# A change to a kernel

A Trainium2 kernel in raw Bass for eight cores. Each change is traced through the code before it is run; then its result is given, and at the end why.

## The inputs

From the reference program:

~~~python
D_MODEL = 1024
BATCH = 1
SEQ = 2048
DEPTH = 1
CONV_WIDTH = D_MODEL
CONV_K = 3
MLA_HEADS = 8
QK_NOPE = 128
QK_ROPE = 64
V_HEAD = 128
Q_LORA = 384
KV_LORA = 256
MLA_WIDTH = MLA_HEADS * V_HEAD
ROPE_THETA = 10000.0
Q_BLOCK = 128
EPS = 1e-6
_SEGMENTS = [CONV_WIDTH, CONV_WIDTH, CONV_WIDTH, CONV_WIDTH,
             Q_LORA, KV_LORA, QK_ROPE, MLA_WIDTH,
             D_MODEL, D_MODEL]
N_IN = int(sum(_SEGMENTS))
SPLIT_POINTS = [int(v) for v in np.cumsum(_SEGMENTS)[:-1]]
kernel_name = "hybrid_conv_mla_gated_merge"
_drawn_inputs = setup_inputs
def setup_inputs(seed: int = 0) -> dict:
    key = jax.random.key(seed)
    ks = jax.random.split(key, 20)
    f32 = jnp.float32
    def w(k, shape, fan_in):
        return jax.random.normal(k, shape, f32) * (fan_in ** -0.5)
    def gain(k, shape):
        return 1.0 + 0.01 * jax.random.normal(k, shape, f32)
    x = jax.random.normal(ks[0], (BATCH, SEQ, D_MODEL), f32)
    c = jax.random.normal(ks[1], (BATCH, D_MODEL), f32)
    positions = jnp.broadcast_to(jnp.arange(SEQ, dtype=jnp.int32)[None, :], (BATCH, SEQ))
    return {
        "x": x,
        "c": c,
        "positions": positions,
        "w_ada": w(ks[2], (DEPTH, D_MODEL, 3 * D_MODEL), D_MODEL) * 0.1,
        "b_ada": 0.01 * jax.random.normal(ks[3], (DEPTH, 3 * D_MODEL), f32),
        "g_pre": gain(ks[4], (DEPTH, D_MODEL)),
        "w_in": w(ks[5], (DEPTH, D_MODEL, N_IN), D_MODEL),
        "conv_w": w(ks[6], (DEPTH, CONV_K, CONV_WIDTH), CONV_K),
        "w_conv_out": w(ks[7], (DEPTH, CONV_WIDTH, D_MODEL), CONV_WIDTH),
        "g_q": gain(ks[8], (DEPTH, Q_LORA)),
        "w_uq": w(ks[9], (DEPTH, Q_LORA, MLA_HEADS * (QK_NOPE + QK_ROPE)), Q_LORA),
        "g_kv": gain(ks[10], (DEPTH, KV_LORA)),
        "w_ukv": w(ks[11], (DEPTH, KV_LORA, MLA_HEADS * (QK_NOPE + V_HEAD)), KV_LORA),
        "w_mla_out": w(ks[12], (DEPTH, MLA_WIDTH, D_MODEL), MLA_WIDTH),
        "w_out": w(ks[13], (DEPTH, D_MODEL, D_MODEL), D_MODEL),
        "g_post": gain(ks[14], (DEPTH, D_MODEL)),
    }
def setup_inputs(seed=0):
    import zlib
    import numpy as np
    out = dict(_drawn_inputs(seed))
    spreads = {}
    factors = {'b_ada': 5.474,
     'g_pre': 8.0,
     'g_q': 22.993,
     'w_uq': 6.15,
     'g_kv': 24.445,
     'w_ukv': 3.416,
     'w_mla_out': 3.444,
     'g_post': 64.0}
    for name, (base, spread) in spreads.items():
        noise = np.random.default_rng([zlib.crc32(name.encode()), seed]).standard_normal(out[name].shape)
        drawn = base * np.exp(spread * noise) if base else spread * noise
        out[name] = __import__('jax').numpy.asarray(drawn.astype(out[name].dtype))
    for name, factor in factors.items():
        out[name] = (out[name] * factor).astype(out[name].dtype)
    return out
~~~

## The kernel

This version passes the check below. Parts that the changes do not touch are left out, as marked.

~~~python
from contextlib import ExitStack
import numpy as np
import concourse.bass as bass
from concourse import mybir
CORES = 8
P = 128
SEQ, D = 2048, 1024
KD = D // P
SB = SEQ // P
RUN = P // CORES
OWN = SB * RUN
TB = OWN // P
CONV_K = 3
PAD = CONV_K - 1
HALO = SB * PAD
EXT = OWN + HALO
EXT_AT = [*range(0, EXT - P, P), EXT - P]
HEADS, NOPE, ROPE, VD = 8, 128, 64, 128
HALF = ROPE // 2
Q_LORA, KV_LORA = 384, 256
KQ, KL = Q_LORA // P, KV_LORA // P
KVW = KV_LORA + ROPE
EPS = 1e-6
ROPE_THETA = 10000.0
SCALE = float((NOPE + ROPE) ** -0.5)
MASKED = -3.0e38
CH = 512
# ... lines 28 to 31 left out
ACT = mybir.ActivationFunctionType
ALU = mybir.AluOpType
AX = mybir.AxisListType
C_BADA = 0
C_GPRE = C_BADA + 3 * KD
C_GQ = C_GPRE + KD
C_CONV = C_GQ + KQ
C_GPOST = C_CONV + CONV_K * KD
C_ROW = C_GPOST + KD
N_CST = C_ROW + 1
ROUND = 12582912.0
def _parts(x, bits, n):
    out = []
    for _ in range(n - 1):
        e = np.floor(np.log2(x))
        step = 2.0 ** (e - bits + 1)
        p = np.floor(x / step) * step
        out.append(float(p))
        x = x - p
    return out + [float(np.float32(x))]
TWO_PI = _parts(2.0 * np.pi, 8, 5)
TURN_STEPS = 2 + 2 * len(TWO_PI)
TAB_STEPS = 2 + 2 * TURN_STEPS + 1
TABLE = SB + TB
RAW = 4
RING, RING_F = 3, 5
RING_START = 6
START = RING + RING_START
AHEAD = 2
UNITS = []
TILES = []
FIRST = KQ + 4
H_GROUPS = [(0, 2), (2, 3), (3, 4), (4, 5), (5, 6), (6, 7), (7, 8)]
H_POOL = 7
BY_POOL = (2, 4)
START_LOW = {3: 0, 6: 1, 7: 2, 10: 3, 11: 4, 12: 5, 14: 6}
START_ROOT = 1
R_AT = 128
ADA_RAW = 7
START_LOADS = [("ada", 0), ("ada", 1), ("ada", 2), ("ada", 3), ("w1", 0), ("ada", 4), ("ada", 5), ("w1", 1), ("ada", 6),
               ("ada", 7), ("w1", 2), ("ada", 8), ("ada", 9), ("w1", 3), ("ada", 10), ("ada", 11), ("w1", 4), ("w1", 5),
               ("ada", 12), ("ada", 13), ("w1", 6), ("ada", 14), ("ada", 15), ("w1", 7), ("w1", 8)]
START_PRODUCTS = [(n, k) for n in range(3) for k in range(4)] + [(n, 4) for n in range(3)] + [(3, k) for k in range(5)] \
    + [(n, 5) for n in range(4)] + [(4, k) for k in range(6)] + [(5, k) for k in range(6)] + [(n, 6) for n in range(6)] \
    + [(6, k) for k in range(7)] + [(n, 7) for n in range(FIRST)]
EXTRA = {}
W_TILES = []
def _unit(kind, i, tile=None):
    if tile is not None and tile not in W_TILES:
        W_TILES.append(tile)
        TILES.append(tile)
    UNITS.append((kind, i, W_TILES.index(tile) if tile is not None else None))
def _plan():
# ... lines 85 to 88 left out
    for i in range(KD):
        for kind in "vcbz":
            _unit(kind, i, ("w1", w1))
            w1 += 1
            if (kind, i) == ("c", 1):
                _unit("qss", 0)
            if kind == "z" and i >= 1:
                TILES.append(("stat", 2 * (i - 1)))
                TILES.append(("stat", 2 * (i - 1) + 1))
    for kind in ("ga", "ya", "zz", "gb"):
        for j in range(KD):
            _unit(kind, j, ("w1", w1))
            w1 += 1
            if kind == "ga":
                TILES.append(("gate", j))
            if kind == "ya" and j < 2:
                TILES.append(("stat", SB - 2 + j))
            if kind == "ya" and j in (5, 6):
                _unit("gg", j - 5)
            if kind == "ga" and j in (1, 4, 7):
                _unit("kvb", j // 3)
    def keys(g):
        for a in (KL, *range(KL)):
            _unit("kt", (g, a))
    def queries(kind, half):
        for tb in range(TB):
            _unit(kind, (tb, half), ("qr", half) if kind == "qr" else None)
    for b in range(SB):
        _unit("kv", b, ("xt", b))
        if 4 <= b < SB - 1:
            EXTRA[len(UNITS) - 1] = [(b // 4 - 1, b % 4)]
        if b in (7, 11, 15):
            keys((b - 7) // 4)
        if b in (3, 7, 11, 15):
            for h in (b // 2 - 1, b // 2):
                _unit("q", h, ("uq", h // 2))
        if b in (6, 9):
            queries("qr", b // 8)
# ... lines 127 to 137 left out
KW_BEHIND = [("w1", 20 + 4 * part) for part in range(KL + 1)]
LAST_GATE = [t for t in W_TILES if t[0] == "w1"][-1]
W_FINAL = len(W_TILES)
# ... lines 141 to 143 left out
UNIT_AT = {(kind, i): n for n, (kind, i, _) in enumerate(UNITS)}
TILE_AT = {t: s for s, t in enumerate(TILES)}
W_AT = {t: j for j, t in enumerate(W_TILES)}
LAST_USE = {}
# ... lines 148 to 150 left out
N_UNITS = len(UNITS)
DEEP = 2 * RAW
DEEP_FROM, DEEP_TO = START + RAW, TILE_AT[("w1", KQ + 5 * KD)]
RAW_PLACE, RAW_TURN, RAW_BEFORE = [], [], []
# ... lines 155 to 163 left out
ROTARY = {}
# ... lines 165 to 167 left out
def tile_width(t):
    kind = t[0]
    if kind in ("uq", "qr"):
        return 2 * Q_LORA
    return 1024
def latent_columns(i):
    n = ROPE if i == KL else P
    return slice(i * P, i * P + n), slice(i * D, i * D + KD * n), n
OL_PAIRS = [[], [0], [1], [2, 3]]
OL_EARLY = SB - 2
F_EARLY = 2
A_UNITS = [[0, 1, 2, 3], [4, 5], [6, 7]] + [[b] for b in range(8, SB)]
EXP_AHEAD = 2
CHUNKS, GROUPS = [], []
# ... lines 182 to 191 left out
CHUNK_N, BANK_USE = {}, {}
# ... lines 193 to 198 left out
SCORE_USES = list(_uses)
SEGMENTS = {}
BLOCK_END = {}
# ... lines 202 to 207 left out
GROUP_N = {}
# ... lines 209 to 211 left out
GROUP_END = [max(s for (u, i, _), s in SEGMENTS.items() if GROUP_N[u, i] == n) for n in range(len(GROUP_N))]
# ... lines 213 to 233 left out
STEPS = attention_steps()
TURNS = {s[0:1] + s[1:]: n for n, s in enumerate(x for x in STEPS if x[0] in ("turn", "out"))}
P_LAST = {}
# ... lines 237 to 239 left out
def build(nc, xo, xtok, pos, cst, crow, gkv, invf, hmask, wada, xall, xt, w1, kvw, uq, qr, uk, uv, mo, wo, out):
    with ExitStack() as ctx:
        sem = lambda name: ctx.enter_context(nc.semaphore(name))
        sems = lambda name, n: [sem(f"{name}{i}") for i in range(n)]
        psum = ctx.enter_context(nc.psum_tensor("psum", [P, 8, CH], F32))
        base = (nc.sbuf_base + 63) // 64 * 64
        def at(name, kib, shape, dt=F32):
            return nc.alloc_sbuf_tensor_at(name, [P] + list(shape), dt, offset=base + int(kib * 1024))
        ones = at("ones", 0, [P])
        ident = at("ident", 0.5, [P])
        ident_b = at("ident_b", 1, [P], BF16)
        mask_b = at("mask_b", 1.25, [P], BF16)
        consts = at("consts", 1.5, [N_CST])
        ada = at("ada", 1.8125, [3 * KD])
        a_col = at("a_col", 1.90625, [KD])
        g_col = at("g_col", 1.9375, [KD])
        scale_b = at("scale_b", 2.78125, [KD])
        x_ss = at("x_ss", 1.96875, [SB])
        r_tok = at("r_tok", 2.03125, [SB])
        st_t = at("st_t", 2.09375, [3, SB])
        kv_ss = at("kv_ss", 2.28125, [SB])
        kv_t = at("kv_t", 2.34375, [4, SB])
        o_ss = at("o_ss", 2.59375, [TB, 2])
        o_t = at("o_t", 2.625, [TB, 4])
        half_mask = at("half_mask", 2.65625, [HALO])
        cos_t = at("cos_t", 2.8125, [TABLE, HALF])
        sin_t = at("sin_t", 5.0625, [TABLE, HALF])
        gkv_row = at("gkv_row", 7.3125, [KV_LORA])
        kv_bias = at("kv_bias", 8.3125, [KVW])
        gg = at("gg", 9.5625, [D])
        row_max = at("row_max", 7.3125, [SB, 4])
        row_sum = at("row_sum", 7.5625, [SB, 4])
# ... lines 272 to 275 left out
        R = 13.5625
# ... lines 277 to 317 left out
        lat = at("lat", R + 20, [8, KVW])
# ... lines 319 to 329 left out
        qt_hi = at("qt_hi", R, [KL, SB, HEADS, RUN], F32R)
        qt_lo = at("qt_lo", R + 16, [KL, SB, HEADS, RUN], F32R)
# ... lines 332 to 379 left out
        m_a_d = nc.dram_tensor("m_a_d", (P, KD, OWN), F32)
        zgate_d = nc.dram_tensor("zgate_d", (P, KD, OWN), F32)
        gate_b_d = nc.dram_tensor("gate_b_d", (P, KD, OWN), F32)
# ... lines 383 to 426 left out
        p_full = sem("p_full")
        p_free = sems("p_free", 8)
        u_act = sem("u_act")
# ... lines 430 to 439 left out
        lt_step = sem("lt_step")
        lt_root = sem("lt_root")
        lat_n = sem("lat_n")
# ... lines 443 to 472 left out
        blk = ctx.enter_context(nc.Block())
        def bank(n):
            return psum[:, n % 8, :]
        def wait_free(eng, n):
            eng.wait_ge(p_free[n % 8], n // 8 + 1)
        def free(ins, n):
            ins.then_inc(p_free[n % 8], 1)
        def unit(*key):
            return UNIT_AT[key]
        def w_split(j):
            if RING <= j < START:
                return start_hi[j - RING], start_lo[j - RING]
            if j < W_FINAL:
                slot = j if j < RING else (j - RING_START) % RING
                return w_hi[:, slot, :], w_lo[:, slot, :]
            f = j - W_FINAL
            return f_hi[:, f % RING_F, :], f_lo[:, f % RING_F, :]
        def w_buffer_free(eng, j):
# ... lines 491 to 493 left out
            if j < W_FINAL:
                before = j - RING if j >= START + RING else j - START
                eng.wait_ge(p_full, LAST_USE[before] + 1)
            elif f < 0:
                eng.wait_ge(s_full, len(CHUNK_N))
# ... lines 499 to 504 left out
        def raw_tile(s):
            place = RAW_PLACE[s]
            return raw_a[:, place, :] if place < RAW else raw_b[:, place - RAW, :]
        def tile_in(eng, t):
            if t[0] == "ada":
                eng.wait_ge(ada_in[t[1] % ADA_RAW], 16 * (t[1] // ADA_RAW + 1))
                return ada_raw[t[1] % ADA_RAW][:]
            s = TILE_AT[t]
            eng.wait_ge(raw_in[RAW_PLACE[s]], 16 * (RAW_TURN[s] + 1))
            return raw_tile(s)[:, 0:tile_width(t)]
        def stop_at(n):
            for m in range(n, -1, -1):
                if UNITS[m][2] is not None:
                    j = min(UNITS[m][2] + AHEAD, W_FINAL - 1)
                    if n < FIRST:
                        j = START + min(n, 1)
                    return TILE_AT[W_TILES[j]]
        ACT_UNITS = {}
        for n, (kind, i, _) in enumerate(UNITS):
# ... lines 524 to 526 left out
        def _(sp):
            def load_ada(i):
                if i >= ADA_RAW:
                    before = i - ADA_RAW
                    by_pool = sum(m <= before for m in BY_POOL)
                    if before in BY_POOL:
                        sp.wait_ge(prod_ready, by_pool)
                    else:
                        sp.wait_ge(ada_done, before + 1 - by_pool)
                sp.dma_start(ada_raw[i % ADA_RAW][:], wada[i]).then_inc(ada_in[i % ADA_RAW], 16)
            source = {"gate": wada, "stat": xall, "w1": w1, "xt": xt, "uq": uq, "qr": qr,
                      "uk": uk, "uv": uv, "mo": mo, "wo": wo}
            def load(s):
                kind, i = t = TILES[s]
                if RAW_PLACE[s] >= RAW and RAW_BEFORE[s] is None:
                    for j in (RING, RING + 1):
                        sp.wait_ge(p_full, LAST_USE[j] + 1)
                if RAW_BEFORE[s] is not None:
                    before = TILES[RAW_BEFORE[s]]
# ... lines 546 to 563 left out
            sp.dma_start(inv_f[:], invf.to_broadcast([P, HALF])).then_inc(pos_in, 16)
            sp.dma_start(gkv_row[:], gkv.to_broadcast([P, KV_LORA])).then_inc(pos_in, 16)
            for s, t in enumerate(TILES):
                if s < START:
# ... lines 568 to 574 left out
                if t == LAST_GATE:
                    for j in range(KD):
                        wait_free(sp, unit("ya", j))
                        wait_free(sp, unit("zz", j))
                    sp.dma_start(m_a_d.ap(), m_a[:]).then_inc(ma_out, 16)
                    sp.dma_start(zgate_d.ap(), zgate[:]).then_inc(zg_out, 16)
                if t == ("xt", 4):
                    for j in range(KD):
                        wait_free(sp, unit("gb", j))
                    sp.dma_start(gate_b_d.ap(), gate_b[:]).then_inc(gb_out, 16)
                if t == ("mo", 0):
                    sp.wait_ge(p_full, unit("q", HEADS - 1) + 1)
                    sp.wait_ge(zg_out, 16)
                    sp.dma_start(zgate2[:], zgate_d.ap()).then_inc(zg_in, 16)
# ... lines 589 to 602 left out
            sp.wait_ge(out_done, 16 * 2 * TB)
        def subtract(eng, out_, x, hi):
            return eng.tensor_tensor(out_, x, hi.bitcast(F32), ALU.subtract)
        def latents(heads, late):
            blocks = slice(OL_EARLY, SB) if late else slice(0, OL_EARLY)
            cols = slice(blocks.start * RUN, blocks.stop * RUN)
            return (o_lat[:, :, heads, blocks].rearrange("p a h b r -> p a h (b r)"),
                    ol_hi[:, :, heads, cols], ol_lo[:, :, heads, cols])
        def latents_low(eng, heads, part, signal):
            x, hi, lo = latents(heads, part == HEADS // 2)
            eng.wait_ge(ol_hi_r, part + 1)
            subtract(eng, lo, x, hi).then_inc(signal, 1)
        def two_heads(pair):
            return slice(2 * pair, 2 * pair + 2)
        @blk.gpsimd
        def _(pool):
            pool.memset(ones[:], 1.0).then_inc(ready, 1)
            pool.memset(ident[:], 0.0).then_inc(ready, 1)
            pool.memset(ident_b[:], 0.0).then_inc(ready, 1)
            pool.wait_ge(ready, 3)
# ... lines 623 to 651 left out
            def key_turn(g):
# ... lines 653 to 659 left out
                for b in range(4):
                    wait_free(pool, unit("kv", 4 * g + b))
                if g >= 1:
                    pool.wait_ge(key_turned, g)
# ... lines 664 to 668 left out
                if g >= 2:
                    pool.wait_ge(p_full, unit("kt", (g - 2, KL)) + 1)
                for d in range(2):
                    pool.tensor_tensor(k_rope[:, g % 2, :, d * ROPE:d * ROPE + HALF], rt_k[:, 0], rt_k[:, 1], ALU.subtract)
# ... lines 673 to 675 left out
            def product_of(m):
                x = tile_in(pool, ("ada", BY_POOL[m]))
                if m >= 1:
                    pool.wait_ge(ada_act, m)
                pool.tensor_tensor(product[:], x, c_row[:], ALU.mult).then_inc(prod_ready, 1)
            def h_low(k):
                pool.wait_ge(hhi_ready, k + 1)
                subtract(pool, h_lo[:, k, :], h_f[:, k, :], h_hi[:, k, :]).then_inc(hlo_p, 1)
            pool.wait_ge(crow_in, 16)
            product_of(0)
# ... lines 686 to 695 left out
        def _(act):
# ... lines 697 to 701 left out
            def prepare(t):
                kind, i = t
                if kind == "stat":
                    x = tile_in(act, t)
                    if i >= 1:
                        act.wait_ge(stat_done, i)
                    act.activation(junk_a[:], x, ACT.Square, accum_out=x_ss[:, i:i + 1]).then_inc(stat_done, 1)
                elif t in W_AT:
                    j = W_AT[t]
                    x = tile_in(act, t)
                    w_buffer_free(act, j)
                    act.activation(w_split(j)[0][:, 0:tile_width(t)], x, ACT.Copy).then_inc(whi, 1)
            def product_sum(m):
                act.wait_ge(prod_ready, m + 1)
                column = BY_POOL[m] // 2 + KD * (BY_POOL[m] % 2)
                act.activation(product[:], product[:], ACT.Copy, accum_out=ada[:, column:column + 1]).then_inc(ada_act, 1)
            def h_block(k):
                g = [g for g, (first, end) in enumerate(H_GROUPS) if first <= k < end][0]
                act.wait_ge(col_step, 2 * g + 3)
                act.wait_ge(xr_ready, 1 + k // (KD // 2))
                for dst in (h_hi, h_f):
                    ins = act.activation(dst[:, k, :], h_f[:, k, :], ACT.Identity, bias=ada[:, k:k + 1],
                                         scale=a_col[:, k:k + 1])
                ins.then_inc(hhi_ready, 1)
# ... lines 726 to 735 left out
            h_block(3)
            for k in range(4, KD):
                prepare(W_TILES[k - 1])
                if k == KD - 1:
                    prepare(W_TILES[FIRST])
                h_block(k)
            for j in range(FIRST + 1, START):
                prepare(W_TILES[j])
            def y_high(i):
                act.wait_ge(y_ready, i + 1)
                act.activation(y_hi[:, i, :], y_t[:, i % 2, :], ACT.Copy).then_inc(yhi_r, 1)
            def key_extra(g, s):
                if s == 1:
                    act.wait_ge(lt_step, 5 * g + 1)
                    act.activation(kv_t[:, 1, 4 * g:4 * g + 4], kv_t[:, 0, 4 * g:4 * g + 4], ACT.Sqrt).then_inc(lt_root, 1)
                if s == 2:
                    four = slice(4 * (g % 2), 4 * (g % 2) + 4)
                    act.wait_ge(lat_n, 4 * g + 4)
                    act.activation(kn_hi[:, 4 * g:4 * g + 4, :], lat[:, four, 0:KV_LORA], ACT.Copy).then_inc(kn_hi_r, 1)
            place = START
            for n, (kind, i, _) in enumerate(UNITS):
                while place <= stop_at(n - 1 if n == unit("kv", SB - 1) else n):
                    prepare(TILES[place])
                    place += 1
                if kind == "qlat":
                    act.wait_ge(p_full, n + 1)
                    act.activation(q_lat[:, i, :], bank(n)[:, 0:OWN], ACT.Copy)
                    free(act.activation(q_sq[:, i, :], bank(n)[:, 0:OWN], ACT.Square), n)
                elif kind == "v":
                    if i == 2:
                        act.wait_ge(qs_step, 1)
                        act.activation(r_q[:, 1, :], r_q[:, 0, :], ACT.Sqrt).then_inc(qs_root, 1)
                    act.wait_ge(p_full, n + 1)
                    if i >= 2:
                        wait_free(act, unit("c", i - 2))
                    act.activation(v_t[:, i % 2, 0:OWN], bank(n)[:, 0:OWN], ACT.Copy).then_inc(u_act, 1)
                    if i == 3:
                        for k in range(KQ):
                            act.wait_ge(qn_f, k + 1)
                            act.activation(qn_hi[:, k, :], q_lat[:, k, :], ACT.Copy).then_inc(qn_hi_r, 1)
                elif kind == "c" and i == KD - 1:
                    act.wait_ge(tab_step, TAB_STEPS)
                    act.activation(s_half[:], ang[:], ACT.Sin, scale=0.5).then_inc(tab_sin, 1)
                    act.activation(sin_t[:], ang[:], ACT.Sin).then_inc(tab_sin, 1)
                elif kind == "b" and i >= 1:
                    y_high(i - 1)
                elif kind in ("z", "zz"):
                    act.wait_ge(p_full, n + 1)
                    if kind == "zz" and i < 2:
                        wait_free(act, unit("z", KD - 2 + i))
                    elif i >= 2:
                        wait_free(act, unit(kind, i - 2))
                    if kind == "z" and i >= 2:
                        act.wait_ge(y_ready, i - 1)
                    act.activation(sg_t[:, i % 2, :], bank(n)[:, 0:OWN], ACT.Sigmoid).then_inc(u_act, 1)
                elif kind in ("ga", "gb"):
                    if kind == "ga" and i == 2:
                        y_high(KD - 1)
                    act.wait_ge(p_full, n + 1)
                    dst = gate_a if kind == "ga" else gate_b
                    free(act.activation(dst[:, i, :], bank(n)[:, 0:OWN], ACT.Sigmoid), n)
                elif kind == "gg":
                    act.wait_ge(p_full, n + 1)
                    free(act.activation(gg[:, i * CH:(i + 1) * CH], bank(n), ACT.Copy), n)
                elif kind == "kvb":
                    cols, _, width = latent_columns(i)
                    act.wait_ge(p_full, n + 1)
                    free(act.activation(kv_bias[:, cols], bank(n)[:, 0:width], ACT.Copy), n)
                elif kind == "kv":
                    if i == 0:
                        act.wait_ge(st_step, 1)
                        act.activation(st_t[:, 1, :], st_t[:, 0, :], ACT.Sqrt).then_inc(st_root, 1)
                    wait_free(act, n)
                    if i >= 1:
                        act.wait_ge(lat_sq, i)
                    act.activation(junk_l[:], lat[:, i % 8, 0:KV_LORA], ACT.Square,
                                   accum_out=kv_ss[:, i:i + 1]).then_inc(lat_sq, 1)
                elif kind == "kt":
                    g, a = i
                    cols = slice(g * CH, (g + 1) * CH)
                    dst = kT_hi[:, a, cols] if a < KL else kr_hi[:, cols]
                    act.wait_ge(p_full, n + 1)
                    act.activation(dst, bank(n), ACT.Copy).then_inc(u_act, 1)
                elif kind == "q":
                    act.wait_ge(p_full, n + 1)
                    act.wait_ge(zg_out, 16)
                    act.wait_ge(ma_out, 16)
                    act.activation(qd_hi[:, i, :], bank(n)[:, 0:OWN], ACT.Copy).then_inc(u_act, 1)
                elif kind == "qrt":
                    tb, half = i
                    act.wait_ge(p_full, n + 1)
                    act.wait_ge(gb_out, 16)
                    dst = qr_s[:, 8 * tb:8 * tb + 8, 4 * half:4 * half + 4, :].rearrange("p b h r -> p h b r")
                    src = bank(n).rearrange("p (h b r) -> p h b r", h=4, b=8)
                    for h in range(4):
                        ins = act.activation(dst[:, h], src[:, h], ACT.Copy)
                    ins.then_inc(u_act, 1)
                elif kind == "qt":
                    h, a = i
                    act.wait_ge(p_full, n + 1)
                    if i == (0, 0):
                        act.wait_ge(gb_out, 16)
                    act.activation(qt_hi[:, a, :, h, :], bank(n)[:, 0:OWN].rearrange("p (b r) -> p b r", r=RUN),
                                   ACT.Copy).then_inc(u_act, 1)
                if n - 2 >= 0 and UNITS[n - 2][0] == "kvb":
                    part = UNITS[n - 2][1]
                    cols, part_i, _ = latent_columns(part)
                    act.wait_ge(kw_scaled, part + 1)
                    act.activation(kw_hi[:, :, cols], kw_raw[:, part_i].rearrange("p (k n) -> p k n", k=KD),
                                   ACT.Copy).then_inc(kw_hi_r, 1)
                for g, step in EXTRA.get(n, []):
                    key_extra(g, step)
            def exponentials(u, first, end):
                for b, c, s_bank, off, w in CHUNKS[u][first:end]:
                    if c == 0:
                        act.wait_ge(nm_ready, b + 1)
                    if off == 0 and u >= 2:
                        act.wait_ge(t_full, P_LAST[u - 2] + 1)
                    act.activation(probs[:, u % 2, off:off + w], psum[:, s_bank, 0:w], ACT.Exp,
                                   bias=neg_max[:, b:b + 1], scale=SCALE,
                                   accum_out=row_sum[:, b, c:c + 1]).then_inc(s_free[s_bank], 1)
            exponentials(0, 0, len(CHUNKS[0]))
            for what, u, i in STEPS:
                if what == "turn":
# ... lines 860 to 862 left out
                    if g >= 3:
                        act.wait_ge(pv_done, GROUP_END[g - 3] + 1)
                    act.activation(pt_hi[:, g % 3, 0:w], psum[:, 4 + k % 2, 0:w], ACT.Copy).then_inc(pt_hi_r, 1)
                    if len(A_UNITS[u]) == 1:
                        exponentials(u, i + EXP_AHEAD, i + EXP_AHEAD + 1)
                    if u == len(A_UNITS) - 1:
                        act.wait_ge(s_full, len(CHUNK_N))
                        early = TURNS["out", u - 1, OL_EARLY - 1]
                        act.wait_ge(t_free[early % 2], early // 2 + 1)
                        for pair in OL_PAIRS[i]:
                            x, hi, _ = latents(two_heads(pair), False)
                            act.activation(hi, x, ACT.Copy).then_inc(ol_hi_r, 1)
                        if i == HEADS // 2 - 1:
                            for f in range(F_EARLY):
                                prepare(W_TILES[W_FINAL + f])
                elif what == "out":
                    k = TURNS[what, u, i]
                    act.wait_ge(t_full, k + 1)
                    for a in range(KL):
                        ins = act.activation(o_lat[:, a, :, i, :],
                                             psum[:, 4 + k % 2, a * P:(a + 1) * P].rearrange("p (h r) -> p h r", r=RUN),
                                             ACT.Copy)
                    ins.then_inc(t_free[k % 2], 1)
                elif what == "softmax" and u + 1 < len(A_UNITS):
                    exponentials(u + 1, 0, EXP_AHEAD if len(A_UNITS[u + 1]) == 1 else len(CHUNKS[u + 1]))
            act.wait_ge(pv_done, len(SEGMENTS))
            act.wait_ge(t_free[(len(TURNS) - 1) % 2], (len(TURNS) + 1) // 2)
            x, hi, _ = latents(slice(0, HEADS), True)
            act.activation(hi, x, ACT.Copy).then_inc(ol_hi_r, 1)
            for f in range(F_EARLY, 4):
                prepare(W_TILES[W_FINAL + f])
            for h in range(HEADS):
                act.wait_ge(f_free[h % 4], h // 4 + 1)
                act.activation(o_hi[:, h, :], o_g[:, h, :], ACT.Copy).then_inc(og_hi_r, 1)
            prepare(W_TILES[W_FINAL + 4])
            for n in range(KD):
                prepare(W_TILES[W_FINAL + RING_F + n])
                act.wait_ge(m_ready, n + 1)
                act.activation(m_hi[:, n, :], m_a2[:, n, :], ACT.Copy).then_inc(m_hi_r, 1)
            for j in range(W_FINAL + RING_F + KD, len(W_TILES)):
                prepare(W_TILES[j])
# ... lines 904 to 914 left out
        def _(dve):
            def newton(r, root, mean, step, done):
                dve.reciprocal(r, root).then_inc(step, 1)
                dve.wait_ge(step, done + 1)
                dve.scalar_tensor_tensor(out=root, in0=r, scalar=-0.5, in1=r, op0=ALU.mult, op1=ALU.mult).then_inc(step, 1)
                dve.wait_ge(step, done + 2)
                dve.tensor_tensor(root, root, mean, ALU.mult).then_inc(step, 1)
                dve.wait_ge(step, done + 3)
                dve.scalar_tensor_tensor(out=r, in0=root, scalar=1.5, in1=r, op0=ALU.add, op1=ALU.mult).then_inc(step, 1)
                dve.wait_ge(step, done + 4)
# ... lines 925 to 927 left out
            def modulation(t, column, done):
                x = tile_in(dve, t)
                if done >= 1:
                    dve.wait_ge(ada_done if t[0] == "ada" else gate_done, done)
                dve.scalar_tensor_tensor(out=junk[:], in0=x, scalar=1.0, in1=c_row[:], op0=ALU.mult, op1=ALU.mult,
                                         accum_out=ada[:, column:column + 1])\
                   .then_inc(ada_done if t[0] == "ada" else gate_done, 1)
            def prepare(t):
                kind, i = t
                if kind == "gate":
                    modulation(t, 2 * KD + i, i)
                elif t in W_AT:
                    j = W_AT[t]
                    cols = slice(0, tile_width(t))
                    hi, lo = w_split(j)
                    dve.wait_ge(whi, j + 1)
                    subtract(dve, lo[:, cols], raw_tile(TILE_AT[t])[:, cols], hi[:, cols]).then_inc(wlo, 1)
            dve.tensor_scalar(scale_b[:], consts[:, C_BADA + KD:C_BADA + 2 * KD], 1.0, None, ALU.add).then_inc(col_step, 1)
            dve.wait_ge(col_step, 1)
# ... lines 947 to 954 left out
            def h_columns(g):
                first, end = H_GROUPS[g]
                last = 2 * end - 1
                dve.wait_ge(ada_done, last + 1 - sum(i <= last for i in BY_POOL))
                if sum(i <= last for i in BY_POOL):
                    dve.wait_ge(ada_act, sum(i <= last for i in BY_POOL))
                m = slice(first, end)
                dve.tensor_tensor(ada[:, m], ada[:, m], consts[:, C_BADA + first:C_BADA + end], ALU.add)
                dve.tensor_tensor(a_col[:, m], ada[:, KD + first:KD + end], scale_b[:, m], ALU.add).then_inc(col_step, 1)
                dve.wait_ge(col_step, 2 * g + 2)
                dve.tensor_tensor(a_col[:, m], a_col[:, m], consts[:, C_GPRE + first:C_GPRE + end], ALU.mult).then_inc(col_step, 1)
            def normed(half):
                dve.wait_ge(rb_ready, 1)
                rows = slice(half * KD // 2, (half + 1) * KD // 2)
                dve.tensor_tensor(h_f[:, rows, :], h_f[:, rows, :],
                                  psum[:, 7, R_AT:R_AT + EXT].unsqueeze(1).to_broadcast([P, KD // 2, EXT]),
                                  ALU.mult).then_inc(xr_ready, 1)
            def h_low(m):
                dve.wait_ge(hhi_ready, m + 1)
                subtract(dve, h_lo[:, m, :], h_f[:, m, :], h_hi[:, m, :]).then_inc(hlo_d, 1)
            dve.wait_ge(crow_in, 16)
            for i in range(2 * KD):
# ... lines 977 to 996 left out
            h_low(KD - 1)
            for j in range(FIRST, START):
                prepare(W_TILES[j])
            def y_low(i):
                dve.wait_ge(yhi_r, i + 1)
                subtract(dve, y_lo[:, i, :], y_t[:, i % 2, :], y_hi[:, i, :]).then_inc(ylo_r, 1)
            def key_extra(g, s):
                blocks = slice(4 * g, 4 * g + 4)
                four = slice(4 * (g % 2), 4 * (g % 2) + 4)
                if s == 0:
                    dve.wait_ge(lat_sq, 4 * g + 4)
                    dve.tensor_scalar(kv_t[:, 0, blocks], kv_ss[:, blocks], 1.0 / KV_LORA, EPS, ALU.mult, ALU.add).then_inc(lt_step, 1)
                if s == 1:
                    dve.wait_ge(lt_root, g + 1)
                    newton(kv_t[:, 2, blocks], kv_t[:, 1, blocks], kv_t[:, 0, blocks], lt_step, 5 * g + 1)
                    for b in range(4):
                        x = lat[:, 4 * (g % 2) + b, 0:KV_LORA]
                        dve.scalar_tensor_tensor(out=x, in0=x, scalar=kv_t[:, 2, 4 * g + b:4 * g + b + 1],
                                                 in1=gkv_row[:], op0=ALU.mult, op1=ALU.mult).then_inc(lat_n, 1)
                if s == (3 if g < SB // 4 - 2 else 2):
                    dve.wait_ge(kn_hi_r, g + 1)
                    subtract(dve, kn_lo[:, 4 * g:4 * g + 4, :], lat[:, four, 0:KV_LORA],
                             kn_hi[:, 4 * g:4 * g + 4, :]).then_inc(kn_lo_r, 1)
            place = START
            for n, (kind, i, _) in enumerate(UNITS):
                while place <= stop_at(n - 1 if n == unit("kv", SB - 1) else n):
                    prepare(TILES[place])
                    place += 1
                x = bank(n)[:, 0:OWN]
                if kind == "v":
                    if i == 6:
                        for k in range(KD):
                            ins = dve.tensor_scalar(b_bc[:, k, :], ones[:], ada[:, k:k + 1], None, ALU.mult)
                        ins.then_inc(bb_ready, 1)
# ... lines 1031 to 1037 left out
                    if i == 4:
                        for k in range(KQ):
                            dve.wait_ge(qn_hi_r, k + 1)
                            subtract(dve, qn_lo[:, k, :], q_lat[:, k, :], qn_hi[:, k, :]).then_inc(qn_lo_r, 1)
                    if i >= 2:
                        wait_free(dve, unit("c", i - 2))
                    dve.wait_ge(u_act, ACT_UNITS[n])
                    free(dve.tensor_tensor(v_t[:, i % 2, OWN:EXT], bank(n)[:, OWN:EXT], half_mask[:], ALU.mult), n)
                elif kind == "c":
                    dve.wait_ge(p_full, n + 1)
                    wait_free(dve, unit("v", i))
                    if i >= 1:
                        dve.wait_ge(cv_step, 3 * i)
# ... lines 1051 to 1065 left out
                elif kind == "b":
                    dve.wait_ge(p_full, n + 1)
                    dve.wait_ge(cv_step, 3 * i + 3)
                    free(dve.tensor_tensor(cv_t[:, i % 2, :], x, cv_t[:, i % 2, :], ALU.mult), n)
                    if i >= 1:
                        y_low(i - 1)
                elif kind == "z":
                    dve.wait_ge(u_act, ACT_UNITS[n])
                    if i >= 2:
                        dve.wait_ge(ylo_r, i - 1)
                    free(dve.tensor_tensor(y_t[:, i % 2, :], x, sg_t[:, i % 2, :], ALU.mult), n)
                    wait_free(dve, n)
                    wait_free(dve, unit("b", i))
                    dve.tensor_tensor(y_t[:, i % 2, :], y_t[:, i % 2, :], cv_t[:, i % 2, :], ALU.mult).then_inc(y_ready, 1)
                    if i == KD - 1:
# ... lines 1081 to 1090 left out
                elif kind == "ya":
                    if i == 3:
# ... lines 1093 to 1100 left out
                        ins.then_inc(diag_ready, 1)
                    dve.wait_ge(p_full, n + 1)
                    wait_free(dve, unit("ga", i))
                    free(dve.tensor_tensor(m_a[:, i, :], x, gate_a[:, i, :], ALU.mult), n)
                elif kind == "zz":
                    dve.wait_ge(u_act, ACT_UNITS[n])
                    free(dve.tensor_tensor(zgate[:, i, :], x, sg_t[:, i % 2, :], ALU.mult), n)
                elif kind == "kvb":
                    _, part_i, width = latent_columns(i)
                    dve.wait_ge(p_full, n + 1)
                    for k in range(KD):
                        cols = kw_raw[:, part_i][:, k * width:(k + 1) * width]
# ... lines 1113 to 1117 left out
                elif kind == "qss":
                    dve.wait_ge(p_full, n + 1)
                    free(dve.tensor_scalar(r_q[:, 0, :], x, 1.0 / Q_LORA, EPS, ALU.mult, ALU.add), n)
                    wait_free(dve, n)
                    dve.sem_inc(qs_step, 1)
                elif kind == "kv":
                    if i == 0:
                        dve.wait_ge(st_root, 1)
                        newton(r_tok[:], st_t[:, 1, :], st_t[:, 0, :], st_step, 1)
                        for j in range(KL + 1):
                            wait_free(dve, unit("kvb", j))
                        wait_free(dve, unit("zz", KD - 1))
                    if i >= 8 and i % 4 == 0:
                        dve.wait_ge(kn_lo_r, i // 4 - 1)
                        dve.wait_ge(kr_step, i // 4 - 1)
                    dve.wait_ge(p_full, n + 1)
                    free(dve.scalar_tensor_tensor(out=lat[:, i % 8, :], in0=bank(n)[:, 0:KVW], scalar=r_tok[:, i:i + 1],
                                                  in1=kv_bias[:], op0=ALU.mult, op1=ALU.add), n)
                elif kind == "kt":
                    g, a = i
                    cols = slice(g * CH, (g + 1) * CH)
                    hi, lo = (kT_hi[:, a, cols], kT_lo[:, a, cols]) if a < KL else (kr_hi[:, cols], kr_lo[:, cols])
                    dve.wait_ge(u_act, ACT_UNITS[n])
                    free(subtract(dve, lo, bank(n), hi), n)
                elif kind == "q":
                    dve.wait_ge(u_act, ACT_UNITS[n])
                    free(subtract(dve, qd_lo[:, i, :], x, qd_hi[:, i, :]), n)
                elif kind == "qr":
# ... lines 1146 to 1148 left out
                    c, s_ = (t[:, SB + tb, :].unsqueeze(1).to_broadcast([P, 4, HALF]) for t in (cos_t, sin_t))
                    dve.wait_ge(p_full, n + 1)
                    dve.wait_ge(rotated, ROTARY[i])
                    dve.tensor_tensor(rt[:, 0], q1, c, ALU.mult)
# ... lines 1153 to 1156 left out
                    if half:
                        dve.wait_ge(p_full, unit("qrt", (tb, 0)) + 1)
                    for d in range(2):
                        dve.tensor_tensor(q_rope[tb][:, :, d * ROPE:d * ROPE + HALF], rt[:, 0], rt[:, 1], ALU.subtract)
                        ins = dve.tensor_tensor(q_rope[tb][:, :, d * ROPE + HALF:(d + 1) * ROPE], rt[:, 2], rt[:, 3], ALU.add)
                    ins.then_inc(rotated, 1)
                elif kind == "qrt":
                    tb, half = i
                    dve.wait_ge(u_act, ACT_UNITS[n])
                    rows = slice(ROPE, P)
                    src = bank(n).rearrange("p (h b r) -> p h b r", h=4, b=8)
                    dst = qr_s[:, 8 * tb:8 * tb + 8, 4 * half:4 * half + 4, :].rearrange("p b h r -> p h b r")
                    for h in range(4):
                        ins = subtract(dve, dst[rows, h], src[rows, h], dst[rows, h])
                    free(ins, n)
                elif kind == "qt":
                    h, a = i
                    dve.wait_ge(u_act, ACT_UNITS[n])
                    if i in ((0, 0), (HEADS // 2, 1)):
                        groups = SB // 4 - 1 + a
                        dve.wait_ge(kn_lo_r, groups)
                        dve.wait_ge(kr_step, groups)
                    free(subtract(dve, qt_lo[:, a, :, h, :], x.rearrange("p (b r) -> p b r", r=RUN), qt_hi[:, a, :, h, :]), n)
                if n >= 3 and UNITS[n - 3][0] == "kvb":
                    part_n = UNITS[n - 3][1]
                    cols, part_i, _ = latent_columns(part_n)
                    dve.wait_ge(kw_hi_r, part_n + 1)
                    subtract(dve, kw_lo[:, :, cols], kw_raw[:, part_i].rearrange("p (k n) -> p k n", k=KD),
                             kw_hi[:, :, cols]).then_inc(kw_lo_r, 1)
                for g, step in EXTRA.get(n, []):
                    key_extra(g, step)
            maxima = [0]
            def row_maximum(u, i):
                b, c, s_bank, _, w = CHUNKS[u][i]
                dve.wait_ge(s_full, CHUNK_N[b, c] + 1)
                dve.tensor_reduce(row_max[:, b, c:c + 1], psum[:, s_bank, 0:w], AX.X, ALU.max).then_inc(mx_step, 1)
                maxima[0] += 1
                if c < b // 4:
# ... lines 1195 to 1216 left out
            for what, u, i in STEPS:
                if what == "scores":
                    row_maximum(u + 1, i)
                elif what == "turn":
                    k, g = TURNS[what, u, i], GROUP_N[u, i]
                    w = P * len(GROUPS[u][i])
                    dve.wait_ge(pt_hi_r, g + 1)
                    subtract(dve, pt_lo[:, g % 3, 0:w], psum[:, 4 + k % 2, 0:w], pt_hi[:, g % 3, 0:w]).then_inc(t_free[k % 2], 1)
                    if u == len(A_UNITS) - 1:
                        for pair in OL_PAIRS[i]:
# ... lines 1227 to 1231 left out
            def gated_low(h):
                dve.wait_ge(og_hi_r, h + 1)
                subtract(dve, o_lo[:, h, :], o_g[:, h, :], o_hi[:, h, :]).then_inc(og_lo_r, 1)
            def gated(h):
                dve.wait_ge(f_full, h + 1)
                if h == 0:
                    dve.wait_ge(zg_in, 16)
                dve.tensor_tensor(o_g[:, h, :], psum[:, h % 4, 0:OWN], zgate2[:, h, :], ALU.mult).then_inc(f_free[h % 4], 1)
# ... lines 1240 to 1251 left out
            def merged_low(n):
                dve.wait_ge(m_hi_r, n + 1)
                subtract(dve, m_lo[:, n, :], m_a2[:, n, :], m_hi[:, n, :]).then_inc(m_lo_r, 1)
            for n in range(KD):
                prepare(W_TILES[W_FINAL + RING_F + n])
# ... lines 1257 to 1271 left out
                def gained(f):
                    half = slice(f * CH, (f + 1) * CH)
                    dve.wait_ge(o_sq_r, 2 * tb + f + 1)
                    dve.tensor_tensor(o_fin[:, tb, half], psum[:, 2 * tb + f, :], gg[:, half], ALU.mult).then_inc(o_gained, 1)
# ... lines 1276 to 1291 left out
        def _(pe):
            def passes(out_, a, b, start, stop):
                pe.matmul(out_, a[0], b[1], start=start, stop=False)
                pe.matmul(out_, a[1], b[0], start=False, stop=False)
                return pe.matmul(out_, a[0], b[0], start=False, stop=stop)
# ... lines 1297 to 1308 left out
            def split_ready(j):
                pe.wait_ge(wlo, j + 1)
            def columns(pair, k, n=P):
                return tuple(x[:, k * n:(k + 1) * n] for x in pair)
            for n, k in START_PRODUCTS:
# ... lines 1314 to 1322 left out
                if k == KD - 1:
                    ins.then_inc(p_full, 1)
            for n, (kind, i, j) in enumerate(UNITS):
                if n < FIRST:
# ... lines 1327 to 1329 left out
                if j is not None:
                    split_ready(j)
                    w = w_split(j)
                o = bank(n)
                if kind in ("v", "c", "b", "z", "ga", "zz", "gb"):
                    width = EXT if kind in "vc" else OWN
                    for k in range(KD):
                        ins = passes(o[:, 0:width], columns(w, k), (h_hi[:, k, 0:width], h_lo[:, k, 0:width]),
                                     k == 0, k == KD - 1)
                elif kind == "ya":
                    for k in range(KD):
                        if i == 0:
                            pe.wait_ge(ylo_r, k + 1)
                        ins = passes(o[:, 0:OWN], columns(w, k), (y_hi[:, k, :], y_lo[:, k, :]), k == 0, k == KD - 1)
                elif kind == "qss":
                    for k in range(KQ):
                        wait_free(pe, unit("qlat", k))
                        ins = pe.matmul(o[:, 0:OWN], ones[:], q_sq[:, k, :], start=k == 0, stop=k == KQ - 1)
                elif kind == "gg":
                    pe.wait_ge(diag_ready, 3)
                    for k in range(4):
                        ins = pe.matmul(o[:, k * P:(k + 1) * P], ones[:], diag[:, 4 * i + k, :], start=True, stop=True,
                                        skip_group_check=True)
                elif kind == "kvb":
                    _, part_i, width = latent_columns(i)
                    x = kw_raw[:, part_i]
                    pe.wait_ge(kw_in, 16 * (KL + 1))
                    pe.wait_ge(bb_ready, 1)
                    for k in range(KD):
                        ins = pe.matmul(o[:, 0:width], b_bc[:, k, :], x[:, k * width:(k + 1) * width], start=k == 0,
                                        stop=k == KD - 1)
                elif kind == "kv":
                    if i == 0:
                        pe.wait_ge(kw_lo_r, KL + 1)
                    for k in range(KD):
                        ins = passes(o[:, 0:KVW], columns(w, k), (kw_hi[:, k, :], kw_lo[:, k, :]), k == 0, k == KD - 1)
                elif kind == "kt":
                    g, a = i
                    if a < KL:
                        pe.wait_ge(lat_n, 4 * g + 4)
                    else:
                        pe.wait_ge(key_turned, g + 1)
# ... lines 1372 to 1391 left out
                elif kind == "qt":
                    h, a = i
                    wait_free(pe, unit("q", h))
                    ins = passes(o[:, 0:OWN], columns(w, KL * (h % 4) + a), (qd_hi[:, h, :], qd_lo[:, h, :]), True, True)
                ins.then_inc(p_full, 1)
            for n in range(N_UNITS - 8, N_UNITS):
                wait_free(pe, n)
# ... lines 1399 to 1490 left out
def kernel(x, c, positions, w_ada, b_ada, g_pre, w_in, conv_w, w_conv_out, g_q, w_uq, g_kv, w_ukv,
# ... lines 1492 to 1496 left out
    def cols(v, n):
        return _np.ascontiguousarray(v.reshape(n, P).T)
    def tiles(w):
        k, n = w.shape
        return w.reshape(k // P, P, n // P, P).transpose(2, 1, 0, 3).reshape(n // P, P, k)
# ... lines 1502 to 1539 left out
        at = _np.concatenate([own, _np.maximum(halo, 0)])
# ... lines 1541 to 1553 left out
    for name, a in maps[0].items():
        args[name] = nc.dram_tensor(f"in_{name}", a.shape, _mybir.dt.from_np(a.dtype), kind="ExternalInput").ap()
    out = nc.dram_tensor("out", (TB, P, D), F32, kind="ExternalOutput").ap()
# ... lines 1557 to 1561 left out
~~~

## The check

Each version is built for the chip and then run in the instruction-level simulator with its race detector on. The run must end, and the outputs must be finite and agree with the reference within bounds. A version can fail by a data race, a semaphore race, a deadlock, NaN or inf, wrong values, a read of memory that it has not written, or a refusal by the build. The simulator fills memory that was never written with NaN and refuses most reads of bytes that still belong to an earlier tile.

## Change 1, to the kernel above

~~~diff
--- before.py
+++ after.py
@@ -107,6 +107,8 @@
                 _unit("gg", j - 5)
             if kind == "ga" and j in (1, 4, 7):
                 _unit("kvb", j // 3)
+            if (kind, j) == ("gb", 0):
+                _unit("gain", 0)
     def keys(g):
         for a in (KL, *range(KL)):
             _unit("kt", (g, a))
@@ -253,6 +255,7 @@
         ada = at("ada", 1.8125, [3 * KD])
         a_col = at("a_col", 1.90625, [KD])
         g_col = at("g_col", 1.9375, [KD])
+        k_gain = at("k_gain", 2.609375, [KL])
         scale_b = at("scale_b", 2.78125, [KD])
         x_ss = at("x_ss", 1.96875, [SB])
         r_tok = at("r_tok", 2.03125, [SB])
@@ -748,6 +751,10 @@
                 if s == 1:
                     act.wait_ge(lt_step, 5 * g + 1)
                     act.activation(kv_t[:, 1, 4 * g:4 * g + 4], kv_t[:, 0, 4 * g:4 * g + 4], ACT.Sqrt).then_inc(lt_root, 1)
+                    act.wait_ge(lt_step, 5 * g + 5)
+                    for b in range(4):
+                        x = lat[:, 4 * (g % 2) + b, 0:KV_LORA]
+                        act.activation(x, x, ACT.Copy, scale=kv_t[:, 2, 4 * g + b:4 * g + b + 1]).then_inc(lat_n, 1)
                 if s == 2:
                     four = slice(4 * (g % 2), 4 * (g % 2) + 4)
                     act.wait_ge(lat_n, 4 * g + 4)
@@ -794,6 +801,10 @@
                     act.wait_ge(p_full, n + 1)
                     dst = gate_a if kind == "ga" else gate_b
                     free(act.activation(dst[:, i, :], bank(n)[:, 0:OWN], ACT.Sigmoid), n)
+                elif kind == "gain":
+                    act.wait_ge(p_full, n + 1)
+                    free(act.activation(k_gain[:], bank(n)[:, 0:KL * P].rearrange("p (a n) -> p a n", a=KL)[:, :, 0],
+                                        ACT.Copy), n)
                 elif kind == "gg":
                     act.wait_ge(p_full, n + 1)
                     free(act.activation(gg[:, i * CH:(i + 1) * CH], bank(n), ACT.Copy), n)
@@ -835,8 +846,9 @@
                     act.wait_ge(p_full, n + 1)
                     if i == (0, 0):
                         act.wait_ge(gb_out, 16)
+                        wait_free(act, unit("gain", 0))
                     act.activation(qt_hi[:, a, :, h, :], bank(n)[:, 0:OWN].rearrange("p (b r) -> p b r", r=RUN),
-                                   ACT.Copy).then_inc(u_act, 1)
+                                   ACT.Copy, scale=k_gain[:, a:a + 1]).then_inc(u_act, 1)
                 if n - 2 >= 0 and UNITS[n - 2][0] == "kvb":
                     part = UNITS[n - 2][1]
                     cols, part_i, _ = latent_columns(part)
@@ -881,7 +893,7 @@
                     for a in range(KL):
                         ins = act.activation(o_lat[:, a, :, i, :],
                                              psum[:, 4 + k % 2, a * P:(a + 1) * P].rearrange("p (h r) -> p h r", r=RUN),
-                                             ACT.Copy)
+                                             ACT.Copy, scale=k_gain[:, a:a + 1])
                     ins.then_inc(t_free[k % 2], 1)
                 elif what == "softmax" and u + 1 < len(A_UNITS):
                     exponentials(u + 1, 0, EXP_AHEAD if len(A_UNITS[u + 1]) == 1 else len(CHUNKS[u + 1]))
@@ -1009,10 +1021,6 @@
                 if s == 1:
                     dve.wait_ge(lt_root, g + 1)
                     newton(kv_t[:, 2, blocks], kv_t[:, 1, blocks], kv_t[:, 0, blocks], lt_step, 5 * g + 1)
-                    for b in range(4):
-                        x = lat[:, 4 * (g % 2) + b, 0:KV_LORA]
-                        dve.scalar_tensor_tensor(out=x, in0=x, scalar=kv_t[:, 2, 4 * g + b:4 * g + b + 1],
-                                                 in1=gkv_row[:], op0=ALU.mult, op1=ALU.mult).then_inc(lat_n, 1)
                 if s == (3 if g < SB // 4 - 2 else 2):
                     dve.wait_ge(kn_hi_r, g + 1)
                     subtract(dve, kn_lo[:, 4 * g:4 * g + 4, :], lat[:, four, 0:KV_LORA],
@@ -1176,7 +1184,9 @@
                         groups = SB // 4 - 1 + a
                         dve.wait_ge(kn_lo_r, groups)
                         dve.wait_ge(kr_step, groups)
-                    free(subtract(dve, qt_lo[:, a, :, h, :], x.rearrange("p (b r) -> p b r", r=RUN), qt_hi[:, a, :, h, :]), n)
+                    free(dve.scalar_tensor_tensor(out=qt_lo[:, a, :, h, :], in0=x.rearrange("p (b r) -> p b r", r=RUN),
+                                                  scalar=k_gain[:, a:a + 1], in1=qt_hi[:, a, :, h, :].bitcast(F32),
+                                                  op0=ALU.mult, op1=ALU.subtract), n)
                 if n >= 3 and UNITS[n - 3][0] == "kvb":
                     part_n = UNITS[n - 3][1]
                     cols, part_i, _ = latent_columns(part_n)
@@ -1345,6 +1355,9 @@
                     for k in range(KQ):
                         wait_free(pe, unit("qlat", k))
                         ins = pe.matmul(o[:, 0:OWN], ones[:], q_sq[:, k, :], start=k == 0, stop=k == KQ - 1)
+                elif kind == "gain":
+                    for a in range(KL):
+                        ins = pe.transpose(o[:, a * P:(a + 1) * P], gkv_row[:, a * P:(a + 1) * P], ident[:])
                 elif kind == "gg":
                     pe.wait_ge(diag_ready, 3)
                     for k in range(4):
~~~

### Trace

**1. Diff inventory.**
- `_plan`: unit `("gain", 0)` follows `("gb", 0)`, with no weight tile.
- `k_gain`: `[P, 2]` fp32 at 2.609375 KiB.
- ACT `key_extra` s==1: waits `lt_step` 5g+5, then scales four `lat` blocks in place and increments `lat_n`.
- ACT `gain`: bank n, column 0 of each 128-column half, to `k_gain`; frees the bank.
- ACT `qt`: one extra `wait_free` at (0, 0) and `scale=k_gain[:, a:a+1]`.
- ACT `out`: the same scale on `o_lat`.
- DVE `key_extra`: the four `lat` products go.
- DVE `qt`: `subtract` becomes `scalar_tensor_tensor` with `k_gain`.
- PE `gain`: two transposes of `gkv_row` halves against `ident`.

**2. Numbering of units.** The new unit shifts every later n by one. Banks come from `n % 8`, thresholds from `n // 8 + 1`, positions from `UNIT_AT` and `len(UNITS) - 1`, all computed. `gain` gives one `p_full` increment through the common `ins.then_inc(p_full, 1)`, and one `p_free` through ACT's `free`, so both counts stay one per unit. `UNITS[n - 2]` and `UNITS[n - 3]` test for `kvb`; the last `kvb` follows `ga` 7, and the new unit sits after `gb` 0, so those offsets do not move. `stop_at` steps back over units without a tile. DVE has no `gain` branch and only forms an unused `x`. Units 0 to 6, which use fixed early places, are unaffected. The generic PE wait for bank reuse is in left-out lines 1327-1329.

**3. Space of `k_gain`.** 2.609375 × 1024 = 2672. `o_ss` starts at 2656 and holds 2·2·4 = 16 bytes, ending at 2672. `k_gain` takes 8 bytes to 2680; `o_t` starts at 2688. No printed neighbour overlaps.

**4. PE transposes.** Is `gkv_row` there when PE reads it? Its DMA increments `pos_in` directly after the one for `inv_f`. Both share one semaphore, so a sound wait for `inv_f` must take the full count, which covers `gkv_row`. The angles code is left out, but ACT at `c` 7 has `act.wait_ge(tab_step, TAB_STEPS)`, and those steps depend on `inv_f`. ACT's later `whi` for the `gb` 0 tile follows that wait; DVE's `wlo` follows `whi`; PE's `split_ready` for `gb` 0 precedes the transposes. The exact `pos_in` wait is unseen, so this remains a small risk.

Is `ident` ready? PE has passed `pe.wait_ge(diag_ready, 3)` at `gg`, units earlier. The diagonals' construction is left out; the pool's other early work also precedes the `prod_ready` chain into ACT and PE.

The in-place alias `row_max` begins at 7.3125 KiB, over `gkv_row`. DVE writes it only after `s_full`, which PE raises after its transposes. That order holds.

**5. PSUM and values of `gain`.** Each transpose is fp32 128×128, in and out, filling 256 of 512 columns in one bank. The Trainium skill's PSUM page says a transpose with `first_mm` clears only bits, not data, so the second one does not harm the first. The increment rides on the second transpose; the TensorE page states MATMULs complete in program order. All rows of `gkv_row` are equal, so column 0 of half a has gkv[128a + p] on partition p. The ACT source `[:, :, 0]` is `[P, 2]` with step 128, matching `k_gain`. ACT waits `p_full` n+1, so no collision with PE arises.

**6. The normalisation handshake.** For g=0: DVE at `kv` 4 sets `lt_step` to 1 after `lat_sq` 4; ACT at `kv` 5 takes the root and raises `lt_root`; DVE's `newton` adds four, giving 5; ACT's new wait is 5·0+5 = 5. For g=2 the values are 11 and 15, and for g=3, 16 and 20. The fifth increment lands with `kv_t[:, 2]` written.

Can ACT's new block deadlock? DVE reaches its s==1 at the same unit after its own unit body and `prepare`, which need ACT work of that unit or earlier; ACT does these before its extras. PE's unit n needs nothing later than n from ACT. At `kv` 5, DVE needs `p_full`, then `lt_root`, already raised. No cycle. The placement of g=3 is left out, but the same-unit argument covers any unit.

**7. `lat` hazards.** ACT overwrites blocks whose squares it read; `lt_step` ≥ 5g+1 follows `lat_sq` ≥ 4g+4, so those reads are complete. Pool's key turn uses the rotary part, and ACT writes only columns 0 to 255. ACT s==2 waits `lat_n` 4g+4 for its own writes; PE `kt` waits the same value. DVE's `kn_lo` follows `kn_hi_r`, hence follows the ACT writes. Reuse at `kv` 8 waits `kn_lo_r` 1 and `p_full` of unit `kv` 8, behind PE's `kt` of group 0. `lat_n` has one incrementing engine throughout, so no semaphore ambiguity appears.

**8. Algebra.** Keys and values lose the gain per latent column. Scores contract over latents, and `qt` has latent a·128+p on partitions, so scaling it by `k_gain[:, a]` restores the key gain. `o_lat` also has latents on partitions after its turn, so the scale there restores the value gain once. The rotary part never had it. `qt_hi` is the rounded product, and `qt_lo` is x·gain − hi, the right remainder. No missing or doubled factor remains.

**9. Operands and order.** The `qt` DVE op has one PSUM tensor, one SBUF tensor and a `[P, 1]` fp32 scalar, all starting at partition 0; shapes are `[P, 16, 16]`. The PSUM page allows one PSUM tensor input. ACT takes a per-partition scale by the ScalarE page; the skill does not say more of Copy with one. `k_gain` is awaited by ACT at `qt` (0, 0); DVE reads it after `u_act` of that unit, and `out` follows on ACT. `wait_free` on an already passed count is harmless.

**10. Forecast.** No fault was reached. The riskiest new access is PE's read of `gkv_row`, whose order rests on `act.wait_ge(tab_step, TAB_STEPS)` followed by `whi`, `wlo` and `split_ready`. Remaining doubt lies in the unseen `pos_in` wait and the builder's treatment of Copy with a scale operand. The version should pass.

Verdict before the run: it passes the check (chance of passing: 82 in 100).

### Result

The version was refused by the build.

~~~text
AssertionError: SBUF tensor k_gain_57 offset=19184 not aligned to 32
  line 1570, in kernel: build(nc, out=out, **args)
  line 258, in build: k_gain = at("k_gain", 2.609375, [KL])
  line 249, in at: return nc.alloc_sbuf_tensor_at(name, [P] + list(shape), dt, offset=base + int(kib * 1024))
~~~

## Trying a fix

Step 3 checked `k_gain` only for overlap and left out alignment. The message's `offset=19184` is `base` plus the 2672 of that step, so `base` is 16512, a multiple of 32, while 2672 = 83·32 + 16. A repair needs a free 32-aligned start: `consts` ends at 1808 and `ada` starts at 1856, so 1824 fits.

~~~diff
--- before.py
+++ after.py
@@ -256,5 +256,5 @@
         a_col = at("a_col", 1.90625, [KD])
         g_col = at("g_col", 1.9375, [KD])
-        k_gain = at("k_gain", 2.609375, [KL])
+        k_gain = at("k_gain", 1.78125, [KL])
         scale_b = at("scale_b", 2.78125, [KD])
         x_ss = at("x_ss", 1.96875, [SB])
~~~

1.78125 KiB is 1824 = 57·32, so the start is aligned, and even a 32-byte slot ends at 1856, where `ada` begins. `N_CST` is 68, so `consts` needs 272 bytes from 1536. Left-out allocations could use this gap, though the printed ones around it are closely packed. The build had stopped before any instruction, so Copy with a tensor scale, the transposes and the unseen wait for `gkv_row` are still untested. A pass is likely. Chance of passing: 81 in 100.

The patched version passed the check.

The run confirms that 1824 is an accepted start and that nothing the check exercises meets a conflict there; the patched version was not run on a chip. The patch cures the fault for the check and gives up nothing of the change. The scaled Copy, the transposes and the order before the read of `gkv_row` passed with it. That no left-out allocation uses the gap was likely, not proven by the printed lines.

## Why change 1 failed

The deciding rule is the builder's: the offset of an SBUF tensor placed as here must be a multiple of 32. It comes from the assertion raised in `nc.alloc_sbuf_tensor_at`. Since `base` is rounded up to a multiple of 64, the `kib` term alone decides. Before the change every printed offset in `build` was a multiple of 0.03125 KiB, which is 32 bytes, and that kept these lines legal.

On a chip. The build refuses this version, so no program exists and nothing reaches a chip.

The trace in hindsight. Step 3 went wrong. It took the start in bytes, compared it with `o_ss` and `o_t`, and closed on "No printed neighbour overlaps", as if any free gap were a legal start.

The printed allocations gave the warning. `o_ss` at 2.59375, `o_t` at 2.625, `half_mask` at 2.65625 and the other printed offsets keep to the same step; 2.609375 alone falls at half of it. The 16 bytes behind `o_ss` are the second half of its 32-byte place and hold no aligned start, while the gap between `consts` and `ada` does. The builder's assertion itself is not printed, but the pattern was.

The Trainium skill's SBUF page asks for alignment to the element size, which the refused start meets for fp32; the builder's rule is stricter and decides. Step 10 took that over into a false forecast of a pass, and placed its doubt in `pos_in` and the scale operand. The message concerns neither, and the patched version passed with both unchanged. Recounting the `lt_step` values of step 6 turns up no error.

To carry over. When a change adds a tensor at a hand-written offset, reduce the offset to bytes, with its base included, and test it against 32 as well as against its neighbours' ranges. A gap left behind a small tensor may be only the unusable rest of its 32-byte place.
